# A change to a kernel

A Trainium2 kernel in Tile. Each change is traced through the code before it is run; then its result is given, and at the end why.

## The inputs

From the reference program:

~~~python
D_MODEL = 2048
BATCH = 1
SEQ = 256
DEPTH = 2
HEAD_DIM = 128
N_HEADS_TOTAL = D_MODEL // HEAD_DIM
N_FOX = N_HEADS_TOTAL // 2
N_DIFF = N_HEADS_TOTAL - N_FOX
FOX_WIDTH = N_FOX * HEAD_DIM
DIFF_WIDTH = N_DIFF * HEAD_DIM
MIX_WIDTH = FOX_WIDTH + DIFF_WIDTH
DIFF_QK_DIM = HEAD_DIM // 2
D_FF = 4 * D_MODEL
ROPE_THETA = 500000.0
ROT_DIM = DIFF_QK_DIM // 4
BLOCK_Q = 128
ALPHA = (2.0 * DEPTH) ** 0.25
BETA = (8.0 * DEPTH) ** -0.25
LN_EPS = 1e-5
RMS_EPS = 1e-5
ADA_SCALE = 0.5
_SIZES = [FOX_WIDTH, FOX_WIDTH, FOX_WIDTH, N_FOX, DIFF_WIDTH, DIFF_WIDTH, DIFF_WIDTH]
IN_COLS = sum(_SIZES)
_SPLITS = [int(v) for v in np.cumsum(_SIZES)[:-1]]
kernel_name = "hybrid_fox_diffattn_deepnorm_adaln"
_drawn_inputs = setup_inputs
def setup_inputs(seed: int = 0) -> dict:
    key = jax.random.key(seed)
    ks = jax.random.split(key, 20)
    f32 = jnp.float32
    x = jax.random.normal(ks[0], (BATCH, SEQ, D_MODEL), f32)
    c = jax.random.normal(ks[1], (BATCH, D_MODEL), f32)
    positions = jnp.broadcast_to(jnp.arange(SEQ, dtype=jnp.int32)[None, :], (BATCH, SEQ))
    w_ada = jax.random.normal(ks[2], (DEPTH, D_MODEL, 6 * D_MODEL), f32) * (ADA_SCALE * D_MODEL ** -0.5)
    b_ada = jax.random.normal(ks[3], (DEPTH, 6 * D_MODEL), f32) * 0.02
    col_scale = jnp.concatenate([
        jnp.ones((2 * FOX_WIDTH,), f32), jnp.full((FOX_WIDTH,), BETA, f32),
        jnp.ones((N_FOX + 2 * DIFF_WIDTH,), f32), jnp.full((DIFF_WIDTH,), BETA, f32)])
    w_in = jax.random.normal(ks[4], (DEPTH, D_MODEL, IN_COLS), f32) * (D_MODEL ** -0.5) * col_scale
    b_f = 2.0 + 0.5 * jax.random.normal(ks[5], (DEPTH, N_FOX), f32)
    lambda_q1 = jax.random.normal(ks[6], (DEPTH, DIFF_QK_DIM), f32) * 0.1
    lambda_k1 = jax.random.normal(ks[7], (DEPTH, DIFF_QK_DIM), f32) * 0.1
    lambda_q2 = jax.random.normal(ks[8], (DEPTH, DIFF_QK_DIM), f32) * 0.1
    lambda_k2 = jax.random.normal(ks[9], (DEPTH, DIFF_QK_DIM), f32) * 0.1
    subln_g = 1.0 + 0.02 * jax.random.normal(ks[10], (DEPTH, HEAD_DIM), f32)
    w_o = jax.random.normal(ks[11], (DEPTH, MIX_WIDTH, D_MODEL), f32) * (MIX_WIDTH ** -0.5) * BETA
    ln1_g = 1.0 + 0.02 * jax.random.normal(ks[12], (DEPTH, D_MODEL), f32)
    ln1_b = 0.02 * jax.random.normal(ks[13], (DEPTH, D_MODEL), f32)
    w_up = jax.random.normal(ks[14], (DEPTH, D_MODEL, D_FF), f32) * (D_MODEL ** -0.5)
    w_down = jax.random.normal(ks[15], (DEPTH, D_FF, D_MODEL), f32) * (D_FF ** -0.5) * BETA
    ln2_g = 1.0 + 0.02 * jax.random.normal(ks[16], (DEPTH, D_MODEL), f32)
    ln2_b = 0.02 * jax.random.normal(ks[17], (DEPTH, D_MODEL), f32)
    return {"x": x, "c": c, "positions": positions, "w_ada": w_ada, "b_ada": b_ada,
            "w_in": w_in, "b_f": b_f, "lambda_q1": lambda_q1, "lambda_k1": lambda_k1,
            "lambda_q2": lambda_q2, "lambda_k2": lambda_k2, "subln_g": subln_g,
            "w_o": w_o, "ln1_g": ln1_g, "ln1_b": ln1_b, "w_up": w_up, "w_down": w_down,
            "ln2_g": ln2_g, "ln2_b": ln2_b}
def setup_inputs(seed=0):
    import zlib
    import numpy as np
    out = dict(_drawn_inputs(seed))
    spreads = {}
    factors = {'b_f': 198.592,
     'lambda_q1': 39.584,
     'lambda_k1': 4.29,
     'lambda_q2': 7.972,
     'lambda_k2': 4.619,
     'subln_g': 8.0}
    for name, (base, spread) in spreads.items():
        noise = np.random.default_rng([zlib.crc32(name.encode()), seed]).standard_normal(out[name].shape)
        drawn = base * np.exp(spread * noise) if base else spread * noise
        out[name] = __import__('jax').numpy.asarray(drawn.astype(out[name].dtype))
    for name, factor in factors.items():
        out[name] = (out[name] * factor).astype(out[name].dtype)
    return out
~~~

## The kernel

This version passes the check below.

~~~python
import math
from contextlib import ExitStack
import numpy as np
import concourse.bass as bass
import concourse.tile as tile
from concourse import mybir
from concourse.masks import make_identity
from concourse._compat import with_exitstack
F32 = mybir.dt.float32
F32R = mybir.dt.float32r
I32 = mybir.dt.int32
AF = mybir.ActivationFunctionType
ALU = mybir.AluOpType
PSUM = bass.MemoryType.PSUM
P = 128
D = 2048
S = 256
NT = S // P
KT = D // P
DEPTH = 2
HD = 128
NF = 8
ND = 8
FW = NF * HD
DFF = 4 * D
GRP = 2048
ROT = 16
HALF = ROT // 2
THETA = 500000.0
ALPHA = (2.0 * DEPTH) ** 0.25
LN_EPS = 1e-5
RMS_EPS = 1e-5
BIG = 1e30
CW = 512
OFF_FQ, OFF_FK, OFF_FV = 0, FW, 2 * FW
OFF_FF = 3 * FW
OFF_DQ = OFF_FF + NF
OFF_DK = OFF_DQ + FW
OFF_DV = OFF_DK + FW
RAW_BUFS = 6
W_BUFS = 3
G_BUFS = 11
E1_BUFS = 8
E2_BUFS = 5
PASSES = [(0, 8), (8, 16)]
RATES = (1.22, 0.52, 0.5, 0.7)
def lambda_init(layer):
    return 0.8 - 0.6 * math.exp(-0.3 * layer)
def short(v, bits):
    m, e = math.frexp(v)
    return math.ldexp(float(round(m * 2**bits)), e - bits)
@with_exitstack
def decoder(ctx: ExitStack, tc: tile.TileContext, x, c, positions, w_ada, b_ada, w_in, b_f,
            lambda_q1, lambda_k1, lambda_q2, lambda_k2, subln_g, w_o, ln1_g, ln1_b, w_up, w_down,
            ln2_g, ln2_b, out):
    nc = tc.nc
    const = ctx.enter_context(tc.tile_pool(name="const", bufs=1))
    big = ctx.enter_context(tc.tile_pool(name="big", bufs=1))
    wp = ctx.enter_context(tc.tile_pool(name="wp", bufs=1))
    gp = ctx.enter_context(tc.tile_pool(name="gp", bufs=1))
    sm = ctx.enter_context(tc.tile_pool(name="sm", bufs=2))
    psum = ctx.enter_context(tc.tile_pool(name="psum", bufs=4, space=PSUM))
    def bank():
        return psum.tile([P, 512], F32, tag="bank", name="bank", bufs=4)
    def mm():
        return psum.tile([P, 512], F32, tag="mm", name="mm", bufs=4)
    def g4(shape, name, dtype=F32):
        return gp.tile(shape, dtype, tag="g4", name=name, bufs=G_BUFS)
    def e1(shape, name, dtype=F32):
        return sm.tile(shape, dtype, tag="e1", name=name, bufs=E1_BUFS)
    def e2(shape, name):
        return sm.tile(shape, F32, tag="e2", name=name, bufs=E2_BUFS)
    crow = e1([KT, P], "crow")
    nc.sync.dma_start(crow, c.rearrange("b (a p) -> (b a) p", p=P))
    ident = const.tile([P, P], F32, name="ident")
    make_identity(nc, ident)
    pc = bank()
    nc.tensor.transpose(pc[:, 0:KT], crow, ident[0:KT, 0:KT])
    cact = const.tile([P, KT], F32, name="cact")
    nc.scalar.activation(cact, pc[:, 0:KT], AF.Silu)
    xacc = big.tile([P, NT, D], F32, name="xacc")
    ones = const.tile([P, P], F32, name="ones")
    nc.vector.memset(ones, 1.0)
    ones_r = const.tile([P, P], F32R, name="ones_r")
    nc.vector.tensor_copy(ones_r, ones)
    badaT = []
    for l in range(DEPTH):
        r1 = e1([96, P], "r1")
        nc.sync.dma_start(r1, b_ada[l].rearrange("(a p) -> a p", p=P))
        pv = bank()
        nc.tensor.transpose(pv[:, 0:96], r1, ident[0:96, 0:96])
        bT = const.tile([P, 96], F32, name=f"badaT{l}")
        nc.vector.tensor_copy(bT, pv[:, 0:96])
        badaT.append(bT)
    def split_w(raw, a, b):
        wh = wp.tile([P, a, b], F32R, tag="wh", name="wh", bufs=W_BUFS)
        nc.scalar.copy(wh, raw)
        wl = wp.tile([P, a, b], F32R, tag="wl", name="wl", bufs=W_BUFS)
        nc.vector.tensor_sub(wl, raw, wh.bitcast(F32))
        return wh, wl
    def wload(src, a, b):
        raw = wp.tile([P, a, b], F32, tag="raw", name="raw", bufs=RAW_BUFS)
        nc.sync.dma_start(raw, src)
        return split_w(raw, a, b)
    def ada_sum(l, acc, c0, n, fresh):
        a = 1024 // n
        for kb in range(0, KT, a):
            raw = wp.tile([P, a, n], F32, tag="raw", name="rawa", bufs=RAW_BUFS)
            nc.sync.dma_start(raw, w_ada[l, kb * P:(kb + a) * P, c0:c0 + n].rearrange("(a p) n -> p a n", p=P))
            for j in range(a):
                k = cact[:, kb + j:kb + j + 1]
                if fresh and kb + j == 0:
                    nc.vector.tensor_scalar(acc, raw[:, j, :], k, None, ALU.mult)
                else:
                    nc.vector.scalar_tensor_tensor(acc, raw[:, j, :], k, acc, ALU.mult, ALU.add)
            if kb + a < KT:
                yield
    def ada_T(l, vec, dst, plus, kt0, kt1):
        n = (kt1 - kt0) * P
        acc = gp.tile([P, 1024], F32, tag="acc", name="acc", bufs=1)[:, 0:n]
        yield from ada_sum(l, acc, vec * D + kt0 * P, n, True)
        ps = bank()
        for f in range(kt1 - kt0):
            nc.tensor.matmul(ps[:, f:f + 1], lhsT=acc[:, f * P:(f + 1) * P],
                             rhs=ones[:, 0:1], start=True, stop=True)
        s0 = vec * KT
        nc.vector.scalar_tensor_tensor(dst[:, kt0:kt1], ps[:, 0:kt1 - kt0], plus,
                                       badaT[l][:, s0 + kt0:s0 + kt1], ALU.add, ALU.add)
        ready.add((l, vec, kt0))
        yield
    def ada_G(l, vec):
        gates[l, vec] = []
        for half in range(2):
            c0 = vec * D + half * 1024
            acc = gp.tile([P, 1024], F32, tag="acc", name="acc", bufs=1)
            nc.gpsimd.memset(acc, 0.0)
            nc.sync.dma_start(acc[0:1, :], b_ada[l:l + 1, c0:c0 + 1024])
            yield from ada_sum(l, acc, c0, 1024, False)
            hi, lo = split_w(acc.unsqueeze(1), 1, 1024)
            g = g4([P, 1024], f"gate{l}_{vec}_{half}")
            for q in range(2):
                qs = slice(q * CW, (q + 1) * CW)
                ps = bank()
                nc.tensor.matmul(ps, lhsT=ones_r, rhs=hi[:, 0, qs], start=True, stop=False)
                nc.tensor.matmul(ps, lhsT=ones_r, rhs=lo[:, 0, qs], start=False, stop=True)
                nc.scalar.activation(g[:, qs], ps, AF.Identity, bias=ones[:, 0:1])
            gates[l, vec].append(g)
            ready.add((l, vec, half))
            yield
    modT = {}
    gates = {}
    ready = set()
    side = []
    rate = [0.0, 0.0]
    later = []
    def want_T(l, vec, plus, ranges=((0, 8), (8, 16))):
        if (l, vec) not in modT:
            modT[l, vec] = const.tile([P, KT], F32, name=f"mod{l}_{vec}")
        return [ada_T(l, vec, modT[l, vec], plus, a, b) for a, b in ranges]
    def side_add(gens, per_block):
        side.extend(gens)
        rate[0] = per_block
    def side_pop():
        try:
            next(side[0])
            return True
        except StopIteration:
            side.pop(0)
            return False
    def side_step():
        rate[1] += rate[0]
        while rate[1] >= 1.0 and side:
            if side_pop():
                rate[1] -= 1.0
        if not side:
            rate[1] = 0.0
    def side_flush():
        while side:
            side_pop()
    def gate_part(key, half):
        while key + (half,) not in ready:
            side_pop()
        return gates[key][half]
    def block(src, a, b):
        side_step()
        if later:
            later.pop(0)()
        return wload(src, a, b)
    def proj(po, lhs, wrows, c0, n, kt0, kt1, first=True, last=True):
        for kb in range(kt0, kt1, 2):
            wh, wl = block(wrows(kb, 2, c0, n), 2, n)
            for j in range(2):
                kt = kb + j
                for t in range(NT):
                    hi, lo = lhs(kt, 0, t), lhs(kt, 1, t)
                    o = po[t][:, 0:n]
                    nc.tensor.matmul(o, lhsT=hi, rhs=wh[:, j, :], start=first and kt == kt0, stop=False)
                    nc.tensor.matmul(o, lhsT=hi, rhs=wl[:, j, :], start=False, stop=False)
                    nc.tensor.matmul(o, lhsT=lo, rhs=wh[:, j, :], start=False,
                                     stop=last and kt == kt1 - 1)
    def rows_of(w):
        def f(kb, a, c0, n):
            return w[kb * P:(kb + a) * P, c0:c0 + n].rearrange("(a p) n -> p a n", p=P)
        return f
    mask = const.tile([P, 2, P], F32, name="mask")
    tri = const.tile([P, 2, P], F32, name="tri")
    sel = const.tile([4 * NF, NF], F32, name="sel")
    rowc = const.tile([4 * NF, 5], F32, name="rowc")
    mhalf = const.tile([P, 2], F32, name="mhalf")
    sinT = const.tile([P, NT, HALF], F32, name="sinT")
    cosT = const.tile([P, NT, HALF], F32, name="cosT")
    neglam, subg, bfb, lnT = [], [], [], []
    def constants():
        nc.gpsimd.memset(mhalf, -0.5)
        nc.gpsimd.memset(mask, 0.0)
        nc.gpsimd.affine_select(out=mask[:, 1, :], in_=mask[:, 1, :], compare_op=ALU.is_ge, fill=BIG,
                                base=0, pattern=[[-1, P]], channel_multiplier=1)
        nc.gpsimd.memset(tri, 1.0)
        nc.gpsimd.affine_select(out=tri[:, 0, :], in_=tri[:, 0, :], compare_op=ALU.is_ge, fill=0.0,
                                base=0, pattern=[[1, P]], channel_multiplier=-1)
        nc.gpsimd.memset(sel, 0.0)
        for i in range(4):
            nc.gpsimd.affine_select(out=sel, in_=sel, compare_op=ALU.not_equal, fill=1.0, base=-NF * i,
                                    pattern=[[-1, NF]], channel_multiplier=1)
        nc.gpsimd.memset(rowc, 1.0)
        for i in range(4):
            for base, sign in ((-NF * i, 1), (NF * (i + 1) - 1, -1)):
                nc.gpsimd.affine_select(out=rowc[:, i:i + 1], in_=rowc[:, i:i + 1], compare_op=ALU.is_ge,
                                        fill=0.0, base=base, pattern=[[0, 1]], channel_multiplier=sign)
        nc.gpsimd.affine_select(out=rowc[:, 4:5], in_=rowc[:, 4:5], compare_op=ALU.is_ge, fill=0.0,
                                base=-2 * NF, pattern=[[0, 1]], channel_multiplier=1)
        pos_i = const.tile([P, NT], I32, name="pos_i")
        nc.sync.dma_start(pos_i, positions[0].rearrange("(t p) -> p t", p=P))
        pos_f = const.tile([P, NT], F32, name="pos_f")
        nc.vector.tensor_copy(pos_f, pos_i)
        inv_freq = np.float32(THETA) ** (-np.arange(0, ROT, 2, dtype=np.float32) / np.float32(ROT))
        shp = [P, NT, HALF]
        ang = const.tile(shp, F32, name="ang")
        for i in range(HALF):
            nc.vector.tensor_scalar(ang[:, :, i], pos_f, float(inv_freq[i]), None, ALU.mult)
        RND = 1.5 * 2.0**23
        turn = const.tile(shp, F32, name="turn")
        nc.vector.tensor_scalar(turn, ang, 1.0 / (2 * math.pi), None, ALU.mult)
        nc.vector.tensor_scalar(turn, turn, RND, None, ALU.add)
        nc.vector.tensor_scalar(turn, turn, -RND, None, ALU.add)
        th = const.tile(shp, F32, name="th")
        nc.vector.tensor_scalar(th, turn, RND * 2.0**11, None, ALU.add)
        nc.vector.tensor_scalar(th, th, -RND * 2.0**11, None, ALU.add)
        tl = const.tile(shp, F32, name="tl")
        nc.vector.tensor_sub(tl, turn, th)
        c1 = short(2 * math.pi, 11)
        c2 = short(2 * math.pi - c1, 11)
        c3 = 2 * math.pi - c1 - c2
        for part, coef in ((th, c1), (tl, c1), (th, c2), (tl, c2), (turn, c3)):
            nc.vector.scalar_tensor_tensor(ang, part, -coef, ang, ALU.mult, ALU.add)
        PI_IN = 3.1415925
        nc.vector.tensor_scalar(ang, ang, PI_IN, -PI_IN, ALU.min, ALU.max)
        nc.scalar.activation(sinT, ang, AF.Sin)
        nc.scalar.activation(cosT, ang, AF.Sin, scale=0.5)
        nc.vector.tensor_mul(cosT, cosT, cosT)
        nc.vector.tensor_scalar(cosT, cosT, -2.0, 1.0, ALU.mult, ALU.add)
        for l in range(DEPTH):
            dots = const.tile([P, 2], F32, name=f"dots{l}")
            for i, (a, b) in enumerate(((lambda_q1, lambda_k1), (lambda_q2, lambda_k2))):
                ta = e1([P, 64], "ta")
                tb = e1([P, 64], "tb")
                nc.sync.dma_start(ta, a[l:l + 1, :].broadcast_to([P, 64]))
                nc.sync.dma_start(tb, b[l:l + 1, :].broadcast_to([P, 64]))
                nc.vector.tensor_mul(ta, ta, tb)
                nc.vector.reduce_sum(dots[:, i:i + 1], ta, axis=mybir.AxisListType.X)
            ex = const.tile([P, 2], F32, name=f"ex{l}")
            nc.scalar.activation(ex, dots, AF.Exp)
            nl = const.tile([P, 1], F32, name=f"neglam{l}")
            nc.vector.tensor_sub(nl, ex[:, 1:2], ex[:, 0:1])
            nc.vector.tensor_scalar(nl, nl, -lambda_init(l), None, ALU.add)
            neglam.append(nl)
            sg = const.tile([P, 1], F32, name=f"subg{l}")
            nc.sync.dma_start(sg, subln_g[l].rearrange("(p o) -> p o", o=1))
            nc.vector.tensor_scalar(sg, sg, 1.0 - lambda_init(l), None, ALU.mult)
            subg.append(sg)
            bf = const.tile([P, NF], F32, name=f"bf{l}")
            nc.sync.dma_start(bf, b_f[l:l + 1, :].broadcast_to([P, NF]))
            bfb.append(bf)
            r2 = e1([64, P], "r2")
            for i, v in enumerate((ln1_g, ln1_b, ln2_g, ln2_b)):
                nc.sync.dma_start(r2[i * KT:(i + 1) * KT], v[l].rearrange("(a p) -> a p", p=P))
            pv = bank()
            nc.tensor.transpose(pv[:, 0:64], r2, ident[0:64, 0:64])
            gT = const.tile([P, 64], F32, name=f"lnT{l}")
            nc.vector.tensor_copy(gT, pv[:, 0:64])
            lnT.append(gT)
    def make_h(hT, A, B, kt0, kt1):
        for k2 in range(kt0, kt1, 2):
            pt = bank().rearrange("p (a s) -> p a s", a=2)
            for j in range(2):
                for t in range(NT):
                    nc.tensor.transpose(pt[:, j, t * P:(t + 1) * P],
                                        xacc[:, t, (k2 + j) * P:(k2 + j + 1) * P], ident)
            h32 = e2([P, 2, S], "h32")
            for j in range(2):
                kt = k2 + j
                nc.scalar.activation(h32[:, j, :], pt[:, j, :], AF.Identity,
                                     bias=B[:, kt:kt + 1], scale=A[:, kt:kt + 1])
            nc.vector.tensor_copy(hT[:, k2:k2 + 2, 0, :], h32)
            nc.vector.tensor_sub(hT[:, k2:k2 + 2, 1, :], h32, hT[:, k2:k2 + 2, 0, :].bitcast(F32))
    def add_gated(po, key, ch, stats, last):
        g = gate_part(key, ch // 2)[:, (ch % 2) * CW:(ch % 2 + 1) * CW]
        cs = slice(ch * CW, (ch + 1) * CW)
        for t in range(NT):
            tmp = e2([P, CW], "tmp")
            nc.vector.tensor_mul(tmp, po[t], g)
            nc.vector.tensor_add(xacc[:, t, cs], xacc[:, t, cs], tmp)
            if last:
                nc.vector.bn_stats(stats[:, t, ch, :], xacc[:, t, cs])
    def row_stats(stats):
        res = []
        for t in range(NT):
            mv = sm.tile([P, 2], F32, tag="mv", name="mv")
            nc.vector.bn_aggr(mv, stats[:, t])
            ve = sm.tile([P, 1], F32, tag="ve", name="ve")
            nc.vector.tensor_scalar(ve, mv[:, 1:2], LN_EPS, None, ALU.add)
            rs = sm.tile([P, 1], F32, tag="rs", name="rs")
            nc.gpsimd.tensor_tensor(rs, ve, mhalf[:, 0:1], ALU.pow)
            res.append((mv[:, 0:1], rs))
        return res
    def norm_h(stats, A, B):
        ms = row_stats(stats)
        hT = big.tile([P, KT, 2, S], F32R, tag="hT", name="hT")
        for q in range(4):
            cs = slice(q * CW, (q + 1) * CW)
            for t in range(NT):
                nc.vector.tensor_scalar(xacc[:, t, cs], xacc[:, t, cs], ms[t][0], ms[t][1],
                                        ALU.subtract, ALU.mult)
            make_h(hT, A, B, q * 4, q * 4 + 4)
        return hT
    def affine_later(g, b):
        def piece(ch):
            cs = slice(ch * CW, (ch + 1) * CW)
            gb = e2([P, CW], "gb")
            nc.sync.dma_start(gb, g[:, cs].broadcast_to([P, CW]))
            bb = e2([P, CW], "bb")
            nc.sync.dma_start(bb, b[:, cs].broadcast_to([P, CW]))
            for t in range(NT):
                xs = xacc[:, t, cs]
                nc.vector.scalar_tensor_tensor(xs, xs, ALPHA, gb, ALU.mult, ALU.mult)
                nc.vector.scalar_tensor_tensor(xs, bb, ALPHA, xs, ALU.mult, ALU.add)
        nop = lambda: None
        later.extend([nop] * 4)
        for ch in range(4):
            later.extend([lambda ch=ch: piece(ch), nop, nop])
    def final(stats, g, b):
        gbs = []
        for ch in range(4):
            cs = slice(ch * CW, (ch + 1) * CW)
            gb = g4([P, 2, CW], "gbf")
            nc.sync.dma_start(gb[:, 0, :], g[:, cs].broadcast_to([P, CW]))
            nc.sync.dma_start(gb[:, 1, :], b[:, cs].broadcast_to([P, CW]))
            gbs.append(gb)
        ms = row_stats(stats)
        for ch in range(4):
            cs = slice(ch * CW, (ch + 1) * CW)
            for t in range(NT):
                xs = xacc[:, t, cs]
                nc.vector.scalar_tensor_tensor(xs, xs, ms[t][0], gbs[ch][:, 0, :], ALU.subtract, ALU.mult)
                nc.vector.scalar_tensor_tensor(xs, xs, ms[t][1], gbs[ch][:, 1, :], ALU.mult, ALU.add)
                nc.sync.dma_start(out[0, t * P:(t + 1) * P, cs], xs)
    def split_out(dst, kt, src):
        nc.scalar.copy(dst[:, kt, 0, :], src)
        nc.vector.tensor_sub(dst[:, kt, 1, :], src, dst[:, kt, 0, :].bitcast(F32))
    def heads_T(raw, name):
        oT = g4([P, 4, S], name)
        for h2 in range(0, 4, 2):
            pt = bank().rearrange("p (a s) -> p a s", a=2)
            for j in range(2):
                for t in range(NT):
                    nc.tensor.transpose(pt[:, j, t * P:(t + 1) * P],
                                        raw[:, t, (h2 + j) * HD:(h2 + j + 1) * HD], ident)
            nc.scalar.copy(oT[:, h2:h2 + 2, :], pt)
        return oT
    def softmax_rows(ps, qt):
        nk = (qt + 1) * P
        m = mask[:, 1, :] if qt == 0 else mask.rearrange("p a k -> p (a k)")
        s = e1([P, S], "s")[:, 0:nk]
        mn = sm.tile([P, 1], F32, tag="mn", name="mn", bufs=4)
        nc.vector.tensor_tensor_reduce(s, ps, m, 1.0, 3.0e38, ALU.add, ALU.min, mn)
        su = sm.tile([P, 1], F32, tag="su", name="su", bufs=4)
        nc.scalar.activation(s, s, AF.Exp, bias=mn, scale=-1.0, accum_out=su)
        rs = sm.tile([P, 1], F32, tag="rs4", name="rs", bufs=4)
        nc.vector.reciprocal(rs, su)
        return s, rs
    def probs_T(p0, p1):
        pt = bank()
        nc.tensor.transpose(pt[:, 0:P], p0, ident)
        nc.tensor.transpose(pt[:, P:2 * P], p1[:, 0:P], ident)
        nc.tensor.transpose(pt[:, 2 * P:3 * P], p1[:, P:2 * P], ident)
        pT = sm.tile([P, 3 * P], F32, tag="pT", name="pT", bufs=2)
        nc.scalar.copy(pT, pt[:, 0:3 * P])
        return pT
    def fox_head(h, qT, kT, V, FL, FR, MX):
        j = h % 4
        ps = bank().rearrange("p (a s) -> p a s", a=2)
        pr = []
        for qt in range(NT):
            nk = (qt + 1) * P
            nc.tensor.matmul(ps[:, qt, 0:nk], lhsT=qT[:, j, qt * P:(qt + 1) * P], rhs=kT[:, j, 0:nk],
                             start=True, stop=False)
            nc.tensor.matmul(ps[:, qt, 0:nk], lhsT=FL[:, qt * P:(qt + 1) * P], rhs=FR[:, j, 0:nk],
                             start=False, stop=True)
        for qt in range(NT):
            p, rs = softmax_rows(ps[:, qt, 0:(qt + 1) * P], qt)
            nc.scalar.mul(p, p, rs)
            pr.append(p)
        pT = probs_T(*pr)
        po = bank()
        v = V[h // 4][:, :, (h % 4) * HD:(h % 4 + 1) * HD]
        nc.tensor.matmul(po[:, 0:S], lhsT=v[:, 0, :], rhs=pT[:, 0:S], start=True, stop=False)
        nc.tensor.matmul(po[:, P:S], lhsT=v[:, 1, :], rhs=pT[:, S:S + P], start=False, stop=True)
        split_out(MX, h, po[:, 0:S])
    def diff_head(l, h, qT, kT, V, MX):
        j = h % 4
        pss = [bank().rearrange("p (a s) -> p a s", a=2) for _ in range(2)]
        for qt in range(NT):
            nk = (qt + 1) * P
            for cc in range(2):
                rr = slice(cc * 64, cc * 64 + 64)
                nc.tensor.matmul(pss[cc][:, qt, 0:nk], lhsT=qT[rr, j, qt * P:(qt + 1) * P],
                                 rhs=kT[rr, j, 0:nk], start=True, stop=True)
        pr = []
        for qt in range(NT):
            nk = (qt + 1) * P
            p1, r1 = softmax_rows(pss[1][:, qt, 0:nk], qt)
            nc.vector.tensor_mul(r1, r1, neglam[l])
            nc.scalar.mul(p1, p1, r1)
            p0, r0 = softmax_rows(pss[0][:, qt, 0:nk], qt)
            nc.vector.scalar_tensor_tensor(p0, p0, r0, p1, ALU.mult, ALU.add)
            pr.append(p0)
        pT = probs_T(*pr)
        po = bank()
        v = V[h // 4][:, :, (h % 4) * HD:(h % 4 + 1) * HD]
        nc.tensor.matmul(po[:, 0:P], lhsT=pT[:, 0:P], rhs=v[:, 0, :], start=True, stop=True)
        nc.tensor.matmul(po[:, P:S], lhsT=pT[:, P:S], rhs=v[:, 0, :], start=True, stop=False)
        nc.tensor.matmul(po[:, P:S], lhsT=pT[:, S:S + P], rhs=v[:, 1, :], start=False, stop=True)
        ms = sm.tile([P, NT], F32, tag="ms", name="ms")
        o = e1([P, NT, HD], "o")
        for qt in range(NT):
            nc.scalar.activation(o[:, qt, :], po[:, qt * P:(qt + 1) * P], AF.Square, accum_out=ms[:, qt:qt + 1])
        nc.vector.tensor_scalar(ms, ms, 1.0 / HD, RMS_EPS, ALU.mult, ALU.add)
        ri = sm.tile([P, NT], F32, tag="ri", name="ri")
        nc.gpsimd.tensor_tensor(ri, ms, mhalf, ALU.pow)
        for qt in range(NT):
            nc.scalar.mul(o[:, qt, :], po[:, qt * P:(qt + 1) * P], ri[:, qt:qt + 1])
        pt = bank()
        for qt in range(NT):
            nc.tensor.transpose(pt[:, qt * P:(qt + 1) * P], o[:, qt, :], ident)
        nc.scalar.mul(MX[:, h, 0, :], pt[:, 0:S], subg[l])
        nc.vector.scalar_tensor_tensor(MX[:, h, 1, :], pt[:, 0:S], subg[l], MX[:, h, 0, :].bitcast(F32),
                                       ALU.mult, ALU.subtract)
    def rope(raw):
        v = raw.rearrange("p t (c d) -> p t c d", d=64)
        x1, x2 = v[:, :, :, 0:HALF], v[:, :, :, HALF:ROT]
        cb = cosT.unsqueeze(2).broadcast_to([P, NT, 8, HALF])
        sb = sinT.unsqueeze(2).broadcast_to([P, NT, 8, HALF])
        t = [e1([P, NT, 8, HALF], f"rope{i}") for i in range(4)]
        nc.vector.tensor_mul(t[0], x1, cb)
        nc.vector.tensor_mul(t[1], x2, sb)
        nc.vector.tensor_mul(t[2], x2, cb)
        nc.vector.tensor_mul(t[3], x1, sb)
        nc.vector.tensor_sub(x1, t[0], t[1])
        nc.vector.tensor_add(x2, t[2], t[3])
    def forget(l, hT):
        raw = wp.tile([P, KT, NF], F32, tag="raw", name="fraw", bufs=RAW_BUFS)
        nc.sync.dma_start(raw, w_in[l, :, OFF_FF:OFF_FF + NF].rearrange("(a p) n -> p a n", p=P))
        wf = wp.tile([P, KT, 2 * NF], F32R, tag="wh", name="wf", bufs=W_BUFS)
        nc.scalar.copy(wf[:, :, 0:NF], raw)
        nc.vector.tensor_sub(wf[:, :, NF:2 * NF], raw, wf[:, :, 0:NF].bitcast(F32))
        pw = bank()
        for kt in range(KT):
            nc.tensor.matmul(pw[0:2 * NF], lhsT=wf[:, kt, :], rhs=hT[:, kt].rearrange("p a s -> p (a s)"),
                             start=kt == 0, stop=kt == KT - 1)
        zr = e2([2 * NF, 2, S], "zr")
        nc.scalar.copy(zr, pw[0:2 * NF].rearrange("p (a s) -> p a s", a=2))
        pf = bank()
        for t in range(NT):
            for a in range(2):
                nc.tensor.matmul(pf[:, t * NF:(t + 1) * NF], lhsT=zr[:, a, t * P:(t + 1) * P],
                                 rhs=sel[0:2 * NF, :], start=a == 0, stop=a == 1)
        shp = [P, NT, NF]
        z = sm.tile(shp, F32, tag="fz", name="z", bufs=1)
        nc.vector.tensor_add(z, pf[:, 0:NT * NF].rearrange("p (t n) -> p t n", t=NT),
                             bfb[l].unsqueeze(1).broadcast_to(shp))
        e = sm.tile(shp, F32, tag="fe", name="e", bufs=1)
        u = sm.tile(shp, F32, tag="fu", name="u", bufs=1)
        nc.vector.scalar_tensor_tensor(e, z, -1.0, z, ALU.mult, ALU.min)
        nc.scalar.activation(e, e, AF.Exp)
        nc.vector.tensor_scalar(u, e, 1.0, None, ALU.add)
        lf = sm.tile([P, NT, 4, NF], F32, tag="fl", name="lf", bufs=1)
        nc.scalar.activation(lf[:, :, 0, :], u, AF.Ln)
        nc.vector.tensor_scalar(u, u, -1.0, None, ALU.add)
        nc.vector.tensor_sub(e, e, u)
        nc.vector.tensor_add(e, e, lf[:, :, 0, :])
        nc.vector.tensor_scalar(z, z, 0.0, None, ALU.min)
        for i in range(4):
            nc.vector.tensor_sub(lf[:, :, i, :], z, e)
        R = 4 * NF
        pcum = bank()
        nc.tensor.matmul(pcum[0:R, 0:S], lhsT=lf[:, 0].rearrange("p a n -> p (a n)"),
                         rhs=tri.rearrange("p a k -> p (a k)"), start=True, stop=False)
        nc.tensor.matmul(pcum[0:R, P:S], lhsT=lf[:, 1].rearrange("p a n -> p (a n)"),
                         rhs=tri[:, 0, :], start=False, stop=True)
        fh = e1([R, S], "fh", F32R)
        nc.scalar.copy(fh, pcum[0:R, 0:S])
        fl = e1([R, S], "fl")
        nc.vector.tensor_sub(fl, pcum[0:R, 0:S], fh.bitcast(F32))
        tA = e1([R, S], "tA")
        nc.vector.tensor_scalar(tA, fh.bitcast(F32), rowc[:, 0:1], -1.0, ALU.mult, ALU.mult)
        tB = e1([R, S], "tB")
        nc.vector.tensor_scalar(tB, fl, rowc[:, 1:2], rowc[:, 4:5], ALU.mult, ALU.subtract)
        FL = sm.tile([R, S], F32R, tag="FL", name="FL", bufs=1)
        nc.vector.tensor_sub(FL, tA, tB)
        nc.vector.tensor_scalar(tA, fh.bitcast(F32), rowc[:, 2:3], rowc[:, 0:1], ALU.mult, ALU.add)
        nc.vector.tensor_scalar(tB, fl, rowc[:, 3:4], rowc[:, 1:2], ALU.mult, ALU.add)
        FG = sm.tile([R, S], F32, tag="FG", name="FG", bufs=1)
        nc.vector.tensor_add(FG, tA, tB)
        return FL, FG
    def mixer(l, hT, gate_key, stats, passes):
        wr = rows_of(w_in[l])
        def lhs(kt, part, t):
            return hT[:, kt, part, t * P:(t + 1) * P]
        cols = ([(f"dv{i}", OFF_DV + i * CW, None) for i in range(2)]
                + [(f"d{n}{g}", o + g * CW, s) for g in range(2)
                   for n, o, s in (("q", OFF_DQ, -float(HD // 2) ** -0.5), ("k", OFF_DK, None))]
                + [(f"fv{i}", OFF_FV + i * CW, None) for i in range(2)]
                + [(f"f{n}{g}", o + g * CW, s) for g in range(2)
                   for n, o, s in (("q", OFF_FQ, -float(HD) ** -0.5), ("k", OFF_FK, None))])
        where = {name: (c0, s) for name, c0, s in cols}
        part = {}
        early = None
        if len(passes) > 1:
            early = big.tile([P, 4, NT, CW], F32, tag="hm", name="early", bufs=2)
        def slot(name):
            if early is not None and name in ("dq0", "dk0", "dq1", "dk1"):
                return early[:, ("dq0", "dk0", "dq1", "dk1").index(name)]
            return g4([P, NT, CW], name)
        def chunk(name, kt0=None, kt1=None):
            if kt0 is None:
                kt0, kt1 = passes[-1][0:2]
            c0, scale = where[name]
            po = [mm() for _ in range(NT)]
            proj(po, lhs, wr, c0, CW, kt0, kt1)
            if name not in part:
                r = part[name] = slot(name)
                for t in range(NT):
                    if scale is None:
                        nc.scalar.copy(r[:, t, :], po[t])
                    else:
                        nc.scalar.mul(r[:, t, :], po[t], scale)
            else:
                r = part[name]
                for t in range(NT):
                    if scale is None:
                        nc.vector.tensor_add(r[:, t, :], po[t], r[:, t, :])
                    else:
                        nc.vector.scalar_tensor_tensor(r[:, t, :], po[t], scale, r[:, t, :], ALU.mult, ALU.add)
            return r
        for i, (kt0, kt1, before, after) in enumerate(passes):
            before()
            if i < len(passes) - 1:
                for name, _, _ in cols:
                    chunk(name, kt0, kt1)
                after()
        V = [chunk(f"dv{i}") for i in range(2)]
        FL, FG = forget(l, hT)
        MXd = None
        for g in range(2):
            q = chunk(f"dq{g}")
            rope(q)
            qT = heads_T(q, "dqT")
            k = chunk(f"dk{g}")
            rope(k)
            kT = heads_T(k, "dkT")
            if g == 0:
                MXd = big.tile([P, 8, 2, S], F32R, tag="hm", name="MXd", bufs=2)
            for h in range(g * 4, g * 4 + 4):
                diff_head(l, h, qT, kT, V, MXd)
        V = [chunk(f"fv{i}") for i in range(2)]
        MXf = None
        for g in range(2):
            q = chunk(f"fq{g}")
            qT = heads_T(q, "fqT")
            k = chunk(f"fk{g}")
            kT = heads_T(k, "fkT")
            FR = g4([4 * NF, 4, S], "FR", F32R)
            nc.vector.tensor_mul(FR, FG.unsqueeze(1).broadcast_to([4 * NF, 4, S]),
                                 sel[:, g * 4:g * 4 + 4].unsqueeze(2).broadcast_to([4 * NF, 4, S]))
            if g == 0:
                MXf = big.tile([P, 8, 2, S], F32R, tag="hm", name="MXf", bufs=2)
            for h in range(g * 4, g * 4 + 4):
                fox_head(h, qT, kT, V, FL, FR, MXf)
        def lhs_o(kt, part, t):
            return (MXf if kt < 8 else MXd)[:, kt % 8, part, t * P:(t + 1) * P]
        passes[-1][3]()
        wo = rows_of(w_o[l])
        for chs in ((0, 1), (2,), (3,)):
            pos = [[mm() for _ in range(NT)] for _ in chs]
            for kt0 in (8, 0):
                for ch, po in zip(chs, pos):
                    proj(po, lhs_o, wo, ch * CW, CW, kt0, kt0 + 8, kt0 == 8, kt0 == 0)
            for ch, po in zip(chs, pos):
                add_gated(po, gate_key, ch, stats, True)
    def mlp(l, hT, gate_key, stats):
        for g in range(DFF // GRP):
            Hs = [big.tile([P, 8, 2, S], F32R, tag="hm", name="Hs", bufs=2) for _ in range(2)]
            wu = rows_of(w_up[l])
            for fs in range(GRP // CW):
                c0 = g * GRP + fs * CW
                pu = [mm(), mm(), bank(), bank()]
                for kb in range(0, KT, 2):
                    wh, wl = block(wu(kb, 2, c0, CW), 2, CW)
                    for j in range(2):
                        kt = kb + j
                        for f in range(4):
                            cs = slice(f * P, (f + 1) * P)
                            nc.tensor.matmul(pu[f], lhsT=wh[:, j, cs],
                                             rhs=hT[:, kt].rearrange("p a s -> p (a s)"),
                                             start=kt == 0, stop=False)
                            nc.tensor.matmul(pu[f][:, 0:S], lhsT=wl[:, j, cs], rhs=hT[:, kt, 0, :],
                                             start=False, stop=kt == KT - 1)
                for f2 in range(0, 4, 2):
                    t2 = e2([P, 2, S], "t2")
                    for i in range(2):
                        nc.scalar.copy(t2[:, i, :], pu[f2 + i][:, S:2 * S])
                        nc.vector.tensor_add(t2[:, i, :], pu[f2 + i][:, 0:S], t2[:, i, :])
                    nc.vector.scalar_tensor_tensor(t2, t2, 0.0, t2, ALU.max, ALU.mult)
                    H = Hs[fs // 2]
                    f0 = (fs % 2) * 4 + f2
                    nc.scalar.copy(H[:, f0:f0 + 2, 0, :], t2)
                    nc.vector.tensor_sub(H[:, f0:f0 + 2, 1, :], t2, H[:, f0:f0 + 2, 0, :].bitcast(F32))
            def lhs(kt, part, t):
                return Hs[kt // 8][:, kt % 8, part, t * P:(t + 1) * P]
            wd = rows_of(w_down[l, g * GRP:(g + 1) * GRP, :])
            last = g == DFF // GRP - 1
            for ch in range(4):
                po = [mm() for _ in range(NT)]
                proj(po, lhs, wd, ch * CW, CW, 0, KT)
                add_gated(po, gate_key, ch, stats, last)
    def coeffs(l, sc, sh, ln):
        ll, i = ln
        g, b = lnT[ll][:, i * KT:(i + 1) * KT], lnT[ll][:, (i + 1) * KT:(i + 2) * KT]
        A = sm.tile([P, KT], F32, tag="A", name="A")
        B = sm.tile([P, KT], F32, tag="B", name="B")
        nc.vector.tensor_mul(A, g, modT[l, sc])
        nc.vector.tensor_mul(B, b, modT[l, sc])
        nc.vector.tensor_add(B, B, modT[l, sh])
        return A, B
    def new_stats():
        return sm.tile([P, NT, 4, 6], F32, tag="stats", name="stats")
    nop = lambda: None
    hT = big.tile([P, KT, 2, S], F32R, tag="hT", name="hT")
    passes = []
    for i, (a, b) in enumerate(PASSES):
        def before(i=i, a=a, b=b):
            if i == 0:
                side_add(want_T(0, 1, 1.0, [(a, b)]) + want_T(0, 0, 0.0, [(a, b)]), 0.0)
                side_flush()
            for t in range(NT):
                nc.sync.dma_start(xacc[:, t, a * P:b * P], x[0, t * P:(t + 1) * P, a * P:b * P])
            make_h(hT, modT[0, 1], modT[0, 0], a, b)
            if i == 0:
                constants()
            for t in range(NT):
                later.append(lambda t=t: nc.scalar.mul(xacc[:, t, a * P:b * P], xacc[:, t, a * P:b * P], ALPHA))
            if i + 1 < len(PASSES):
                n = PASSES[i + 1]
                side_add(want_T(0, 1, 1.0, [n]) + want_T(0, 0, 0.0, [n]),
                         2 * 2.0 * (n[1] - n[0]) / (6.0 * (b - a)) + 0.02)
            else:
                side_add([ada_G(0, 2)] + [z for p in zip(want_T(0, 4, 1.0), want_T(0, 3, 0.0)) for z in p], RATES[0])
        def after(i=i):
            if i + 1 < len(PASSES):
                side_flush()
        passes.append((a, b, before, after))
    stats = new_stats()
    mixer(0, hT, (0, 2), stats, passes)
    for l in range(DEPTH):
        if l > 0:
            A, B = coeffs(l, 1, 0, (l - 1, 2))
            hT = norm_h(stats, A, B)
            side_add([z for p in zip(want_T(l, 4, 1.0), want_T(l, 3, 0.0)) for z in p], RATES[2])
            affine_later(ln2_g[l - 1:l], ln2_b[l - 1:l])
            stats = new_stats()
            mixer(l, hT, (l, 2), stats, [(0, KT, nop, nop)])
        side_flush()
        A, B = coeffs(l, 4, 3, (l, 0))
        hT = norm_h(stats, A, B)
        affine_later(ln1_g[l:l + 1], ln1_b[l:l + 1])
        if l == 0:
            side_add([ada_G(0, 5)] + want_T(1, 1, 1.0) + want_T(1, 0, 0.0) + [ada_G(1, 2)], RATES[1])
        else:
            side_add([ada_G(1, 5)], RATES[3])
        stats = new_stats()
        mlp(l, hT, (l, 5), stats)
        side_flush()
    final(stats, ln2_g[1:2], ln2_b[1:2])
_INS = ["x", "c", "positions", "w_ada", "b_ada", "w_in", "b_f", "lambda_q1", "lambda_k1", "lambda_q2",
        "lambda_k2", "subln_g", "w_o", "ln1_g", "ln1_b", "w_up", "w_down", "ln2_g", "ln2_b"]
def kernel(**inputs):
    import concourse.bacc as bacc
    from concourse.bass_utils import run_bass_kernel_spmd
    nc = bacc.Bacc("TRN2", target_bir_lowering=False, num_devices=1)
    arrays, args = {}, []
    for name in _INS:
        a = np.ascontiguousarray(inputs[name])
        arrays[f"in_{name}_dram"] = a
        args.append(nc.dram_tensor(f"in_{name}_dram", a.shape, mybir.dt.from_np(a.dtype),
                                   kind="ExternalInput").ap())
    args.append(nc.dram_tensor("out_0_dram", (1, S, D), F32, kind="ExternalOutput").ap())
    with tile.TileContext(nc) as tc:
        decoder(tc, *args)
    r = run_bass_kernel_spmd(nc, [arrays], core_ids=[0])
    return r.results[0]["out_0_dram"]
~~~

## The check

Each version is built for the chip and then run in the instruction-level simulator with its race detector on. The run must end, and the outputs must be finite and agree with the reference within bounds. A version can fail by a data race, a semaphore race, a deadlock, NaN or inf, wrong values, a read of memory that it has not written, or a refusal by the build. The simulator fills memory that was never written with NaN and refuses most reads of bytes that still belong to an earlier tile. Tile gives a tile its slot at its first write; tiles of one tag take their slots in the order in which the code first writes them, while other ready work may be reordered; a deadlock over slots is found when the kernel is built.

## Change 1, to the kernel above

~~~diff
--- before.py
+++ after.py
@@ -37,13 +37,14 @@
 OFF_DQ = OFF_FF + NF
 OFF_DK = OFF_DQ + FW
 OFF_DV = OFF_DK + FW
-RAW_BUFS = 6
+RAW_BUFS = 4
 W_BUFS = 3
-G_BUFS = 11
+G_BUFS = 10
 E1_BUFS = 8
 E2_BUFS = 5
 PASSES = [(0, 8), (8, 16)]
-RATES = (1.22, 0.52, 0.5, 0.7)
+ADA_BUFS = 3
+OFFS = (3000, 20000, 3000, 20000, 20000)
 def lambda_init(layer):
     return 0.8 - 0.6 * math.exp(-0.3 * layer)
 def short(v, bits):
@@ -105,7 +106,7 @@
     def ada_sum(l, acc, c0, n, fresh):
         a = 1024 // n
         for kb in range(0, KT, a):
-            raw = wp.tile([P, a, n], F32, tag="raw", name="rawa", bufs=RAW_BUFS)
+            raw = wp.tile([P, a, n], F32, tag="rawa", name="rawa", bufs=ADA_BUFS)
             nc.sync.dma_start(raw, w_ada[l, kb * P:(kb + a) * P, c0:c0 + n].rearrange("(a p) n -> p a n", p=P))
             for j in range(a):
                 k = cact[:, kb + j:kb + j + 1]
@@ -113,12 +114,10 @@
                     nc.vector.tensor_scalar(acc, raw[:, j, :], k, None, ALU.mult)
                 else:
                     nc.vector.scalar_tensor_tensor(acc, raw[:, j, :], k, acc, ALU.mult, ALU.add)
-            if kb + a < KT:
-                yield
     def ada_T(l, vec, dst, plus, kt0, kt1):
         n = (kt1 - kt0) * P
         acc = gp.tile([P, 1024], F32, tag="acc", name="acc", bufs=1)[:, 0:n]
-        yield from ada_sum(l, acc, vec * D + kt0 * P, n, True)
+        ada_sum(l, acc, vec * D + kt0 * P, n, True)
         ps = bank()
         for f in range(kt1 - kt0):
             nc.tensor.matmul(ps[:, f:f + 1], lhsT=acc[:, f * P:(f + 1) * P],
@@ -126,8 +125,6 @@
         s0 = vec * KT
         nc.vector.scalar_tensor_tensor(dst[:, kt0:kt1], ps[:, 0:kt1 - kt0], plus,
                                        badaT[l][:, s0 + kt0:s0 + kt1], ALU.add, ALU.add)
-        ready.add((l, vec, kt0))
-        yield
     def ada_G(l, vec):
         gates[l, vec] = []
         for half in range(2):
@@ -135,7 +132,7 @@
             acc = gp.tile([P, 1024], F32, tag="acc", name="acc", bufs=1)
             nc.gpsimd.memset(acc, 0.0)
             nc.sync.dma_start(acc[0:1, :], b_ada[l:l + 1, c0:c0 + 1024])
-            yield from ada_sum(l, acc, c0, 1024, False)
+            ada_sum(l, acc, c0, 1024, False)
             hi, lo = split_w(acc.unsqueeze(1), 1, 1024)
             g = g4([P, 1024], f"gate{l}_{vec}_{half}")
             for q in range(2):
@@ -145,44 +142,25 @@
                 nc.tensor.matmul(ps, lhsT=ones_r, rhs=lo[:, 0, qs], start=False, stop=True)
                 nc.scalar.activation(g[:, qs], ps, AF.Identity, bias=ones[:, 0:1])
             gates[l, vec].append(g)
-            ready.add((l, vec, half))
-            yield
     modT = {}
     gates = {}
-    ready = set()
-    side = []
-    rate = [0.0, 0.0]
     later = []
     def want_T(l, vec, plus, ranges=((0, 8), (8, 16))):
         if (l, vec) not in modT:
             modT[l, vec] = const.tile([P, KT], F32, name=f"mod{l}_{vec}")
-        return [ada_T(l, vec, modT[l, vec], plus, a, b) for a, b in ranges]
-    def side_add(gens, per_block):
-        side.extend(gens)
-        rate[0] = per_block
-    def side_pop():
-        try:
-            next(side[0])
-            return True
-        except StopIteration:
-            side.pop(0)
-            return False
-    def side_step():
-        rate[1] += rate[0]
-        while rate[1] >= 1.0 and side:
-            if side_pop():
-                rate[1] -= 1.0
-        if not side:
-            rate[1] = 0.0
-    def side_flush():
-        while side:
-            side_pop()
-    def gate_part(key, half):
-        while key + (half,) not in ready:
-            side_pop()
-        return gates[key][half]
+        for a, b in ranges:
+            ada_T(l, vec, modT[l, vec], plus, a, b)
+    def want_mod(l, sc, sh, ranges=((0, 8), (8, 16))):
+        for r in ranges:
+            want_T(l, sc, 1.0, [r])
+            want_T(l, sh, 0.0, [r])
+    def background(offset, *jobs):
+        now = tc.cur_priority
+        tc.cur_priority = now + offset
+        for job in jobs:
+            job()
+        tc.cur_priority = now
     def block(src, a, b):
-        side_step()
         if later:
             later.pop(0)()
         return wload(src, a, b)
@@ -304,7 +282,7 @@
             nc.vector.tensor_copy(hT[:, k2:k2 + 2, 0, :], h32)
             nc.vector.tensor_sub(hT[:, k2:k2 + 2, 1, :], h32, hT[:, k2:k2 + 2, 0, :].bitcast(F32))
     def add_gated(po, key, ch, stats, last):
-        g = gate_part(key, ch // 2)[:, (ch % 2) * CW:(ch % 2 + 1) * CW]
+        g = gates[key][ch // 2][:, (ch % 2) * CW:(ch % 2 + 1) * CW]
         cs = slice(ch * CW, (ch + 1) * CW)
         for t in range(NT):
             tmp = e2([P, CW], "tmp")
@@ -562,12 +540,11 @@
                     else:
                         nc.vector.scalar_tensor_tensor(r[:, t, :], po[t], scale, r[:, t, :], ALU.mult, ALU.add)
             return r
-        for i, (kt0, kt1, before, after) in enumerate(passes):
+        for i, (kt0, kt1, before) in enumerate(passes):
             before()
             if i < len(passes) - 1:
                 for name, _, _ in cols:
                     chunk(name, kt0, kt1)
-                after()
         V = [chunk(f"dv{i}") for i in range(2)]
         FL, FG = forget(l, hT)
         MXd = None
@@ -598,7 +575,6 @@
                 fox_head(h, qT, kT, V, FL, FR, MXf)
         def lhs_o(kt, part, t):
             return (MXf if kt < 8 else MXd)[:, kt % 8, part, t * P:(t + 1) * P]
-        passes[-1][3]()
         wo = rows_of(w_o[l])
         for chs in ((0, 1), (2,), (3,)):
             pos = [[mm() for _ in range(NT)] for _ in chs]
@@ -660,8 +636,7 @@
     for i, (a, b) in enumerate(PASSES):
         def before(i=i, a=a, b=b):
             if i == 0:
-                side_add(want_T(0, 1, 1.0, [(a, b)]) + want_T(0, 0, 0.0, [(a, b)]), 0.0)
-                side_flush()
+                want_mod(0, 1, 0, [(a, b)])
             for t in range(NT):
                 nc.sync.dma_start(xacc[:, t, a * P:b * P], x[0, t * P:(t + 1) * P, a * P:b * P])
             make_h(hT, modT[0, 1], modT[0, 0], a, b)
@@ -670,36 +645,28 @@
             for t in range(NT):
                 later.append(lambda t=t: nc.scalar.mul(xacc[:, t, a * P:b * P], xacc[:, t, a * P:b * P], ALPHA))
             if i + 1 < len(PASSES):
-                n = PASSES[i + 1]
-                side_add(want_T(0, 1, 1.0, [n]) + want_T(0, 0, 0.0, [n]),
-                         2 * 2.0 * (n[1] - n[0]) / (6.0 * (b - a)) + 0.02)
+                background(OFFS[0], lambda: want_mod(0, 1, 0, [PASSES[i + 1]]))
             else:
-                side_add([ada_G(0, 2)] + [z for p in zip(want_T(0, 4, 1.0), want_T(0, 3, 0.0)) for z in p], RATES[0])
-        def after(i=i):
-            if i + 1 < len(PASSES):
-                side_flush()
-        passes.append((a, b, before, after))
+                background(OFFS[1], lambda: ada_G(0, 2), lambda: want_mod(0, 4, 3))
+        passes.append((a, b, before))
     stats = new_stats()
     mixer(0, hT, (0, 2), stats, passes)
     for l in range(DEPTH):
         if l > 0:
             A, B = coeffs(l, 1, 0, (l - 1, 2))
             hT = norm_h(stats, A, B)
-            side_add([z for p in zip(want_T(l, 4, 1.0), want_T(l, 3, 0.0)) for z in p], RATES[2])
+            background(OFFS[3], lambda: want_mod(l, 4, 3))
             affine_later(ln2_g[l - 1:l], ln2_b[l - 1:l])
             stats = new_stats()
-            mixer(l, hT, (l, 2), stats, [(0, KT, nop, nop)])
-        side_flush()
+            mixer(l, hT, (l, 2), stats, [(0, KT, nop)])
         A, B = coeffs(l, 4, 3, (l, 0))
         hT = norm_h(stats, A, B)
         affine_later(ln1_g[l:l + 1], ln1_b[l:l + 1])
-        if l == 0:
-            side_add([ada_G(0, 5)] + want_T(1, 1, 1.0) + want_T(1, 0, 0.0) + [ada_G(1, 2)], RATES[1])
-        else:
-            side_add([ada_G(1, 5)], RATES[3])
+        background(OFFS[2], lambda: ada_G(l, 5))
+        if l + 1 < DEPTH:
+            background(OFFS[4], lambda: want_mod(l + 1, 1, 0), lambda: ada_G(l + 1, 2))
         stats = new_stats()
         mlp(l, hT, (l, 5), stats)
-        side_flush()
     final(stats, ln2_g[1:2], ln2_b[1:2])
 _INS = ["x", "c", "positions", "w_ada", "b_ada", "w_in", "b_f", "lambda_q1", "lambda_k1", "lambda_q2",
         "lambda_k2", "subln_g", "w_o", "ln1_g", "ln1_b", "w_up", "w_down", "ln2_g", "ln2_b"]
~~~

### Trace

1. The diff, hunk by hunk.
- Constants: `RAW_BUFS` 6→4 (tag `raw`), `G_BUFS` 11→10 (tag `g4`), new `ADA_BUFS = 3`, and `OFFS` replaces `RATES`.
- `ada_sum`: its tile moves to a new tag `rawa` with 3 slots; the yields go.
- `ada_T`, `ada_G`: plain functions, each traced in one piece. Tags touched: `acc` (1 slot), `bank` (4), `wh`/`wl` (3 each), `g4`.
- The `side_*` helpers go; `want_mod` and `background` are added, the latter shifting `tc.cur_priority`.
- `add_gated` reads `gates[key][ch // 2]` directly.
- `mixer`: `after()` is removed and passes are 3-tuples.
- Driver: ada work is traced at the `background` calls; `ada_G(l + 1, 2)` is traced before `mlp`.

2. SBUF. `raw` slots are 2×512×4 = 4096 B, `rawa` slots 1×1024×4 = 4096 B, `g4` slots 4096 B. Before: 6 + 11 = 17 slots. After: 4 + 3 + 10 = 17 slots. The footprint is unchanged, so the new tag costs no space.

3. Names and first writes. Is `gates[0, 2]` set before `add_gated` reads it? `before()` of pass 1 calls `background(OFFS[1], lambda: ada_G(0, 2), ...)`, which runs the job at once and appends both halves. `gates[l, 5]` is filled before `mlp`, and `gates[1, 2]` before `mlp(0)`. `modT[0, 1]` and `modT[0, 0]` columns 0:8 are written before the first `make_h`; columns 8:16 are traced in pass 0's `before`, ahead of `make_h(hT, ..., 8, 16)`. `modT[0, 4]`, `modT[0, 3]`, `modT[1, *]` are traced before their `coeffs`. The lambdas run inside `background`, so `l` and `i` hold current values. Every read has an earlier writer in trace order.

4. Priorities. `background` changes the scheduling priority only. First writes within a tag stay in code order, so background tiles of `bank`, `wh`, `wl`, `g4` take slots before the foreground tiles traced after them. That delays work without closing a cycle, provided each slot is released by work that needs no later slot. `acc` has 1 slot: `ada_T` releases it after the matmuls into `ps`, `ada_G` after `split_w`. Each `ps` is released by the one read that follows. The `cur_priority` attribute's definition is not printed, and the verdict does not rest on it. The tag whose tiles live long is `g4`, which lost a slot.

5. `g4` during pass 0 (kt 0..8). `chunk` runs over all 12 names. `slot(name)` sends dq0, dk0, dq1, dk1 to `early` (tag `hm`); the rest call `g4([P, NT, CW], name)`. First writes, in order: dv0, dv1, fv0, fv1, fq0, fk0, fq1, fk1. That is 8 live tiles. Their last readers are all in the final pass: dv0 is read by `diff_head` for h 0..3, dv1 for h 4..7, the f tiles later still.

6. `g4` at pass 1's `before()`. `ada_G(0, 2)` is now traced whole here: `g = g4([P, 1024], f"gate{l}_{vec}_{half}")` for half 0 and half 1. These are tiles 9 and 10. Their readers are `nc.vector.tensor_mul(tmp, po[t], g)` in `add_gated`, after the `w_o` projection at the end of the mixer. Live count: 10 of `G_BUFS = 10`.

7. The next `g4` request. `V = [chunk(f"dv{i}") ...]` finds both names in `part` and adds in place, with no new tile. `forget` uses `raw`, `wh`, `bank`, `e1`, `e2` and its own tags. For g = 0, `chunk("dq0")` works in `early`, then `heads_T(q, "dqT")` calls `oT = g4([P, 4, S], name)`, first written by `nc.scalar.copy(oT[:, h2:h2 + 2, :], pt)`. This is tile 11. Can it be written before the gate tiles, given their priority offset of 20000? No: tiles of one tag are first written in code order, and both gates come earlier. Which of the 10 can be released before dqT is written?
- dv0: needs `matmul(..., rhs=v[:, 0, :])` in `diff_head` h 0..3, which needs `pT`, which needs scores from `lhsT=qT[rr, j, ...]`. That is dqT itself, and dkT (tile 12).
- dv1: needs heads 4..7, whose dqT and dkT are tiles 13 and 14, ordered behind tile 11.
- fq0, fk0, fq1, fk1: their last readers are the transposes in `heads_T` into `bank` tiles. Those `bank` tiles come in code order after the `pss` banks of `diff_head` h = 0, whose first write reads dqT.
- fv0, fv1: read by `fox_head`, which needs fqT, a `g4` tile behind tile 11.
- both gates: need `po` of the `w_o` projection, which reads `MXd`, written by `diff_head`.

Each release depends on the write of dqT, and dqT waits for a release. The cycle is closed by data and tag order, whatever the priorities are.

8. Does the count agree with the passing `G_BUFS = 11`? There `ada_G(0, 2)` advanced by `side_step` at 1.22 steps a block, 4 blocks per chunk in pass 1. Half 0 needs 15 yields inside `ada_sum` and writes its gate on step 16; half 1 on step 32. dqT(g0) follows 12 blocks: 14.6, so 14 steps, no gate yet; tile count 9. During dk0, blocks 13–16 reach 19 steps, gate 0 is written: 10. dkT makes 11, exactly the limit. After heads 0..3, dv0, dqT and dkT are free: 8 live. For g = 1, dqT and dkT give 10 at block 24 (29 steps). Gate 1 arrives at step 32, around block 27, after dv1 and those two can go. The peak of 11 matches the old constant, which confirms the lifetimes of step 5. The new order needs 8 + 2 + 2 = 12 and has 10.

9. Remaining places. `raw` with 4 slots: each tile is released by its `split_w` copy and subtract, and `fraw` by the two `wf` writes, so no long holder exists. In `mlp(0)`, `g4` holds four gates, well below 10. In `mixer(1)`, gates 2, dv 2, then dq0, dqT, dk0, dkT give at most 8. `final` takes 4 `gbf` tiles beside 2 gates. With ada work out of the `proj` loops, no `bank()` request falls between the `pu` banks and their readers in `mlp`, so that tag is less pressed than before. No manual semaphores are added or removed, and no arithmetic changes.

10. Weighing. Space, names, operands and values close in steps 2, 3 and 9. One fault is certain on every schedule: tag `g4` is full with 8 partial-projection tiles and 2 gates when `heads_T(q, "dqT")` asks for an eleventh, and every holder waits on dqT. A deadlock over slots is found when the kernel is built, so the forecast is a deadlock reported at build, before any simulation.

Verdict before the run: it deadlocks (chance of passing: 2 in 100).

### Result

The version deadlocked.

~~~text
DeadlockException: Deadlock detected!
Tile acc_4528 (needed by I-4529, InstMemset from kernel.py::133) is waiting for a slot of tag 'acc' (without tag= or offset=, a tile's tag is its name) of pool 'gp' (bufs=1); all of that tag's slots are held by acc_4464.
Tile wh_3802 (needed by I-3803, InstTensorCopy from kernel.py::98) is waiting for a slot of tag 'wh' (without tag= or offset=, a tile's tag is its name) of pool 'wp' (bufs=3); all of that tag's slots are held by wh_3748, wh_3766, wh_3784.
Tile raw_3872 (needed by I-3873, InstDMACopy from kernel.py::104) is waiting for a slot of tag 'raw' (without tag= or offset=, a tile's tag is its name) of pool 'wp' (bufs=4); all of that tag's slots are held by raw_3800, raw_3818, raw_3836, raw_3854.
Tile dqT_2150 (needed by I-2156, InstTensorCopy from kernel.py::356) is waiting for a slot of tag 'g4' of pool 'gp' (bufs=10); all of that tag's slots are held by dv0_593, dv1_670, fk0_1282, fk1_1436, fq0_1205, fq1_1359, fv0_1051, fv1_1128, gate0_2_0_1536, gate0_2_1_1600.
Tile rawa_4540 (needed by I-4541, InstDMACopy from kernel.py::110) is waiting for a slot of tag 'rawa' (without tag= or offset=, a tile's tag is its name) of pool 'wp' (bufs=3); all of that tag's slots are held by rawa_4531, rawa_4534, rawa_4537.
If the tiles on a line above must be live at the same time, raise bufs= for their tag or give some of them another tag.
  line 684, in kernel: with tile.TileContext(nc) as tc:
~~~

## Trying a fix

Step 7 found it: `dqT_2150` is the eleventh `g4` tile, refused while eight partial projections and `gate0_2_0_1536`, `gate0_2_1_1600` hold all 10 slots. The gates must be traced after the diff heads, where only six partials remain; lines 133, 98, 104 and 110 wait downstream.

~~~diff
--- before.py
+++ after.py
@@ -560,4 +560,6 @@
             for h in range(g * 4, g * 4 + 4):
                 diff_head(l, h, qT, kT, V, MXd)
+        if gate_key not in gates:
+            background(OFFS[1], lambda: ada_G(*gate_key))
         V = [chunk(f"fv{i}") for i in range(2)]
         MXf = None
@@ -648,5 +650,5 @@
                 background(OFFS[0], lambda: want_mod(0, 1, 0, [PASSES[i + 1]]))
             else:
-                background(OFFS[1], lambda: ada_G(0, 2), lambda: want_mod(0, 4, 3))
+                background(OFFS[1], lambda: want_mod(0, 4, 3))
         passes.append((a, b, before))
     stats = new_stats()
~~~

The diff half peaks at 8 partials plus `dqT` and `dkT`, exactly 10. Afterwards 6 partials and 2 gates leave two slots; `fq0` and `fk0` are released by their own transposes, so `FR` fits. Layer 1 already has its gates and peaks at 9. No `bank` or `mm` tile is held across the new call, and space is unchanged. The remaining risk is a fault hidden behind the first, in scheduling with shifted priorities. Chance of passing: 88 in 100.

The patched version passed the check.

The pass confirms that the new place removes the cycle; the patched version was not run on a chip. The patch cures the fault; in exchange, the `(0, 2)` gate tiles can be written only after the last `g4` tile of pass 1's diff half has had its first write. "The gates must be traced after the diff heads" is too strong: by count, `G_BUFS` 12, `RAW_BUFS` 3 and `ADA_BUFS` 2 also fit in 17 slots, unrun. "peaks at 9" counts `fq0` and `fk0` as unreleased; only 7 need coexist.

## Why change 1 failed

The deciding rule is stated with the check: tiles of one tag are first written in code order, so a priority offset cannot put a later tile ahead of an earlier one that holds its slot. In the original kernel `side_step` placed gate 0 after the first `dqT` and gate 1 after the differential heads, so the peak just fitted the tag.

On a chip. The build stops while the instructions are being ordered, so no program exists and nothing reaches a chip.

The trace in hindsight. Steps 5 to 7 decided it.

Four of step 8's counts are false because they start `rate[1]` at 0; the gate writes on steps 16 and 32 are right. Pass 0 adds 48 × 0.6867 = 32.96 and takes 32 steps, and `side_flush` does not reset the remaining 0.96.
- "14.6, so 14 steps" is 15.6, so 15.
- "reach 19 steps" is 20.
- "29 steps" is 30.
- "around block 27" is block 26.

Gate 0 still follows dqT (block 13), so the peak of 11 stands. Step 4 noted that the definition of `cur_priority` is not printed and did not rest on it. The patched version keeps `RAW_BUFS = 4`, `G_BUFS = 10` and `rawa`, and its pass supports steps 2 and 9. Step 9's 8 for `mixer(1)` leaves out `FR`: counted the same way, the fox half reaches 9, still below 10. Step 1's driver line leaves out the first `want_mod`, which pass 0's `before` calls outside `background`.

To carry over. When a change moves where tiles of a tag are first written in the code, or shrinks the tag's `bufs`, list that tag's tiles in code order with their last readers, and count at each new request the ones that cannot be released before the new tile is written. A holder whose last reader can finish without the new tile only delays it. A priority offset does not change the order of first writes within a tag.
